# Two-layer sequence trunk: gated LRU with mLSTM, then state-space layer

A Trainium2 kernel in Tile, and a series of changes to it. Each change is traced through the code, then its result is given.

The kernel keeps the activations transposed in SBUF (`acc_t`) and multiplies them with float32 weights split into high and low parts by `load_w`, three matmuls per product in `mm3`. Layer 0 first writes the mLSTM projections to DRAM. It then runs 16 LRU tiles and four attention heads, whose results `outproj` adds into `acc`; layer 1 runs eight groups of state-space heads in the same manner. Secondary work is written as Python generators: `spawn` runs one to its first `yield`, and each `tick` counts all of them down and steps those that reach zero, in the order of the list `gens`. The resulting code order decides which write a read depends on, and the framework derives semaphores, slots and waits from it.

## The inputs

The reference program's inputs, by name, type and shape:

~~~text
x: float32 [1, 512, 2048]
e_norm: float32 [1, 2048]
e_w_in: float32 [1, 2048, 8192]
e_conv_l_w: float32 [1, 4, 2048]
e_conv_l_b: float32 [1, 2048]
e_lru_wa: float32 [1, 16, 128, 128]
e_lru_ba: float32 [1, 2048]
e_lru_wx: float32 [1, 16, 128, 128]
e_lru_bx: float32 [1, 2048]
e_lru_lam: float32 [1, 2048]
e_conv_m_w: float32 [1, 4, 2048]
e_conv_m_b: float32 [1, 2048]
e_w_q: float32 [1, 4, 512, 256]
e_w_k: float32 [1, 4, 512, 256]
e_w_v: float32 [1, 4, 512, 512]
e_w_o: float32 [1, 4, 512, 512]
e_w_if: float32 [1, 4096, 8]
e_b_if: float32 [1, 8]
e_m_norm: float32 [1, 4, 512]
e_w_out: float32 [1, 4096, 2048]
o_norm: float32 [1, 2048]
o_w_in: float32 [1, 2048, 10304]
o_conv_w: float32 [1, 4, 6144]
o_conv_b: float32 [1, 6144]
o_dt_bias: float32 [1, 64]
o_a_log: float32 [1, 64]
o_d_skip: float32 [1, 64]
o_gnorm: float32 [1, 4096]
o_w_out: float32 [1, 4096, 2048]
final_norm: float32 [2048]
~~~

## The kernel

This version passes the check below.

~~~python
from contextlib import ExitStack
import numpy as np
import concourse.bass as bass
import concourse.tile as tile
from concourse import mybir
from concourse._compat import with_exitstack
F32 = mybir.dt.float32
F32R = mybir.dt.float32r
AF = mybir.ActivationFunctionType
ALU = mybir.AluOpType
PSUM = bass.MemoryType.PSUM
DRAM = bass.MemoryType.DRAM
P = 128
S = 512
D = 2048
KD = D // P
EPS = 1e-6
NH = 4
NG = 8
_W = [
    ("e_norm", 16),
    ("ident", 128), ("mask", 128), ("gsel", 36), ("o_norm", 16), ("f_norm", 16),
    ("cl_w", 64), ("cl_b", 16), ("ba", 16), ("bx", 16), ("lam", 16),
    ("cm_w", 64), ("cm_b", 16), ("m_norm", 16), ("b_i", 1), ("b_f", 1),
    ("oc_w", 192), ("oc_b", 48), ("dskip", 32), ("gnorm", 32),
    ("dt_b", 1), ("a_log", 1),
]
OFF = {}
_o = 0
for _n, _c in _W:
    OFF[_n] = (_o, _c)
    _o += _c
NPAR = _o
LAG = dict(P=6, rs=2, late=3, dtr=15, CB=5, xtr=4, st=3, yo=1, att_rs=3, vtr=2, aitr=12, num=4, pr=3)
QS = [(5, 10)] * (NG - 1) + [(3, 6)]
@with_exitstack
def trunk(ctx, tc, x_t, par, w_in0, w_qkvo, w_lru, w_if, w_out0, w_in1, w_out1, out):
    nc = tc.nc
    v, sc, gp, pe = nc.vector, nc.scalar, nc.gpsimd, nc.tensor
    MUL, ADD, SUB, MAX, MIN = ALU.mult, ALU.add, ALU.subtract, ALU.max, ALU.min
    cst = ctx.enter_context(tc.tile_pool(name="cst", bufs=1))
    wp = ctx.enter_context(tc.tile_pool(name="wp", bufs=3))
    pmm = ctx.enter_context(tc.tile_pool(name="pmm", bufs=3, space=PSUM))
    pax = ctx.enter_context(tc.tile_pool(name="pax", bufs=4, space=PSUM))
    pon = ctx.enter_context(tc.tile_pool(name="pon", bufs=1, space=PSUM))
    dr = ctx.enter_context(tc.tile_pool(name="dr", bufs=1, space=DRAM))
    def dma(o, i):
        return nc.sync.dma_start(o, i)
    prm = cst.tile([P, NPAR], F32, name="prm")
    def pc(name, j=0, n=1):
        o = OFF[name][0] + j
        return prm[:, o:o + n]
    ident = pc("ident", 0, 128)
    mask = pc("mask", 0, 128)
    eps = cst.tile([P, 1], F32, name="eps")
    v.memset(eps, EPS)
    ones_r = cst.tile([P, P], F32R, name="ones_r")
    ones = ones_r.bitcast(F32)
    r_bc = cst.tile([P, S], F32, name="r_bc")
    acc_t = cst.tile([P, KD, S], F32, name="acc")
    acc = [acc_t[:, k] for k in range(KD)]
    xh = [cst.tile([P, S], F32R, name=f"xh{k}") for k in range(KD)]
    xl = [cst.tile([P, S], F32R, name=f"xl{k}") for k in range(KD)]
    xpairs = list(zip(xh, xl))
    raws = [cst.tile([P, S + 3], F32, name=f"raw{i}") for i in range(2)]
    for t in raws:
        v.memset(t[:, 0:3], 0.0)
    raw_i = [0]
    def next_raw():
        raw_i[0] += 1
        return raws[raw_i[0] % len(raws)]
    gens = []
    def spawn(g):
        gens.append([0, g])
        step(gens[-1])
    def step(e):
        try:
            e[0] = next(e[1])
        except StopIteration:
            gens.remove(e)
    def tick():
        for e in list(gens):
            e[0] -= 1
            if e[0] <= 0:
                step(e)
    def drain():
        while gens:
            tick()
    def load_w(src, n=512, dst=None):
        with tc.high_priority(offset=3000):
            raw = wp.tile([P, 512], F32, tag="wraw", name="wraw")
            if dst is None:
                hi = wp.tile([P, 512], F32R, tag="whi", name="whi", bufs=4)
                lo = wp.tile([P, 512], F32R, tag="wlo", name="wlo", bufs=4)
            else:
                hi, lo = dst
            nc.sync.dma_start(raw[:, :n], src)
            sc.copy(hi[:, :n], raw[:, :n])
            v.tensor_tensor(lo[:, :n], raw[:, :n], hi[:, :n].bitcast(F32), op=SUB)
        return hi, lo
    def mm3(ps, w, mov, first, last):
        (wh, wl), (mh, ml) = w, mov
        pe.matmul(ps, wh, mh, start=first, stop=False)
        pe.matmul(ps, wh, ml, start=False, stop=False)
        pe.matmul(ps, wl, mh, start=False, stop=last)
    def proj(ps, chunks, mov):
        n = len(mov)
        i = 0
        for c, src in enumerate(chunks):
            hi, lo = load_w(src)
            for kk in range(4):
                ks = slice(kk * P, (kk + 1) * P)
                mm3(ps, (hi[:, ks], lo[:, ks]), mov[i], i == 0, i == n - 1)
                i += 1
            if c < len(chunks) - 1:
                tick()
    def split(hi, lo, src):
        sc.copy(hi, src)
        v.tensor_tensor(lo, src, hi.bitcast(F32), op=SUB)
    def mmt(name="mm"):
        return pmm.tile([P, S], F32, tag="mm", name=name)
    def axt(name="ax"):
        return pax.tile([P, S], F32, tag="ax", name=name)
    def recip(dst, src, w=S):
        for o in range(0, w, P):
            v.reciprocal(dst[:, o:o + P], src[:, o:o + P])
    def rstd(dst, ssq, n):
        hi, lo = st("rh", F32R), st("rl", F32R)
        split(hi, lo, ssq)
        yield LAG["rs"]
        ps = axt("rs")
        pe.matmul(ps, ones_r, hi, start=True, stop=False)
        pe.matmul(ps, ones_r, lo, start=False, stop=True)
        tmp = st("std")
        sc.activation(tmp, ps, AF.Sqrt, bias=eps, scale=1.0 / n)
        recip(dst, tmp)
    def log1p(dst, e, t1, t2):
        v.tensor_scalar(t1, e, 2.0, None, op0=ADD)
        v.reciprocal(t1, t1)
        v.tensor_tensor(t1, e, t1, op=MUL)
        v.tensor_tensor(t2, t1, t1, op=MUL)
        v.tensor_scalar(dst, t2, 1.0 / 15, 1.0 / 13, op0=MUL, op1=ADD)
        for c in (11, 9, 7, 5, 3, 1):
            v.tensor_tensor(dst, dst, t2, op=MUL)
            v.tensor_scalar(dst, dst, 1.0 / c, None, op0=ADD)
        v.scalar_tensor_tensor(dst, t1, 2.0, dst, op0=MUL, op1=MUL)
    def softplus(dst, x, s, t0, t1, t2):
        v.scalar_tensor_tensor(t0, x, -1.0, x, op0=MUL, op1=MAX)
        sc.activation(t0, t0, AF.Exp, scale=-1.0)
        log1p(dst, t0, t1, t2)
        v.tensor_scalar(t0, x, s, 0.0, op0=MUL, op1=MAX)
        v.tensor_tensor(dst, dst, t0, op=ADD)
    def evac(o, a, b, op):
        with tc.high_priority(offset=1000):
            v.tensor_tensor(o, a, b, op=op)
    def conv(dst, raw, w, b):
        sc.activation(dst, raw[:, 3:3 + S], AF.Identity, bias=b, scale=w[:, 3:4])
        for i in range(3):
            v.scalar_tensor_tensor(dst, raw[:, i:i + S], w[:, i:i + 1], dst, op0=MUL, op1=ADD)
    def prenorm(k, norm):
        sc.mul(xh[k], acc[k], pc(norm, k))
        v.scalar_tensor_tensor(xl[k], acc[k], pc(norm, k), xh[k].bitcast(F32), op0=MUL, op1=SUB)
    def sumsq(src, first, ssq, sq, eng=gp):
        if first:
            sc.activation(ssq, src, AF.Square)
        else:
            sc.activation(sq, src, AF.Square)
            eng.tensor_tensor(ssq, ssq, sq, op=ADD)
    def outproj(w_out, g, ys, js, done=None):
        for j in js:
            ps = mmt("po")
            proj(ps, [w_out[j, g]], ys)
            evac(acc[j], acc[j], ps, ADD)
            if done is not None:
                done(j)
            tick()
    def cols(w, j):
        return [w[j, c] for c in range(4)]
    qd = [dr.tile([2, P, S], F32, name=f"qd{h}") for h in range(NH)]
    kd = [dr.tile([2, P, S], F32, name=f"kd{h}") for h in range(NH)]
    vd = [dr.tile([P, 4, S], F32, name=f"vd{h}") for h in range(NH)]
    od = [dr.tile([4, P, S], F32, name=f"od{h}") for h in range(NH)]
    md = dr.tile([2 * NH, S], F32, name="md")
    pL0 = tc.tile_pool(name="L0", bufs=1)
    L0 = pL0.__enter__()
    sp = [L0, 7]
    def st(name="s", dt=F32):
        return sp[0].tile([P, S], dt, tag="s", name=name, bufs=sp[1])
    nlam = L0.tile([P, 16], F32, name="nlam")
    aiT = L0.tile([P, 16], F32, name="aiT")
    ln = [L0.tile([P, 16], F32, name=f"ln{i}") for i in range(3)]
    n0 = OFF["ident"][0]
    dma(prm[:, :n0], par[:, :n0])
    dma(acc_t[:, 0:1], x_t[:, 0:1])
    dma(acc_t[:, 1:2], x_t[:, 1:2])
    for k in range(2, KD, 2):
        dma(acc_t[:, k:k + 2], x_t[:, k:k + 2])
        if k == 4:
            dma(prm[:, n0:], par[:, n0:])
    for k in range(KD):
        prenorm(k, "e_norm")
    v.tensor_scalar(ones_r, mask, 0.0, 1.0, op0=MUL, op1=ADD)
    ssq0 = [st("ssq0"), st("ssq0b")]
    for k in range(KD):
        sumsq(acc[k], k < 2, ssq0[k % 2], None if k < 2 else st("sq"), gp if k % 2 else v)
    def yslot(name):
        return (L0.tile([P, S], F32R, tag="yh", name=name + "h", bufs=8),
                L0.tile([P, S], F32R, tag="yl", name=name + "l", bufs=8))
    pA = tc.tile_pool(name="A", bufs=1)
    PA = pA.__enter__()
    wif = PA.tile([P, 32, 8], F32, name="wif")
    dma(wif, w_if)
    ps_g = pon.tile([P, S], F32, tag="on", name="ps_g")
    v.memset(ps_g, 0.0)
    gcount = [0]
    def gate_mm(kt, rhs):
        for i in range(4):
            pe.matmul(ps_g[32 * i:32 * i + 8, :], wif[:, kt[i]], rhs[i],
                      start=(gcount[0] == 0), stop=(gcount[0] == 7), tile_position=(0, 32 * i))
        gcount[0] += 1
    for h in range(NH):
        xm, xc = [], []
        for t in range(4):
            j = 4 * h + t
            ps = mmt("xm")
            proj(ps, cols(w_in0, 16 + j), xpairs)
            if j == 0:
                v.tensor_tensor(ssq0[0], ssq0[0], ssq0[1], op=ADD)
                spawn(rstd(r_bc, ssq0[0], D))
                drain()
            raw = next_raw()
            evac(raw[:, 3:], ps, r_bc, MUL)
            m = yslot("xm")
            split(m[0], m[1], raw[:, 3:])
            xm.append(m)
            a = st("ca")
            conv(a, raw, pc("cm_w", 4 * j, 4), pc("cm_b", j))
            s = st("cs")
            sc.activation(s, a, AF.Sigmoid)
            v.tensor_tensor(a, a, s, op=MUL)
            c = yslot("xc")
            split(c[0], c[1], a)
            xc.append(c)
            tick()
            if j == 0:
                softplus(nlam, pc("lam", 0, 16), -1.0, *ln)
                v.tensor_scalar(nlam, nlam, -8.0, None, op0=MUL)
        zm = []
        for t in range(4):
            j = 4 * h + t
            ps = mmt("zm")
            proj(ps, cols(w_in0, 48 + j), xpairs)
            z = PA.tile([P, S], F32, tag="zm", name="zm", bufs=4)
            evac(z, ps, r_bc, MUL)
            s = st("zs")
            sc.activation(s, z, AF.Sigmoid)
            v.scalar_tensor_tensor(z, z, pc("m_norm", j), s, op0=MUL, op1=MUL)
            zm.append(z)
            tick()
        def vgen(vt, h, t):
            yield LAG["vtr"]
            pt = axt("vtr")
            for s in range(4):
                pe.transpose(pt[:, s * P:(s + 1) * P], vt[:, s * P:(s + 1) * P], ident)
            vn = PA.tile([P, 4, P], F32, tag="vn", name="vn", bufs=2)
            sc.copy(vn.rearrange("p a b -> p (a b)"), pt)
            dma(vd[h][:, :, t * P:(t + 1) * P], vn)
        def ggen(kt, rhs):
            yield 2
            gate_mm(kt, rhs)
        vts = []
        for t in range(4):
            ps = mmt("v")
            proj(ps, [w_qkvo[h, 4 + t]], xm)
            vt = PA.tile([P, S], F32, tag="vt", name="vt", bufs=5)
            sc.copy(vt, ps)
            vts.append(vt)
            spawn(vgen(vt, h, t))
            tick()
        spawn(ggen([16 + 4 * h + t for t in range(4)], vts))
        for t in range(4):
            ps = mmt("o")
            proj(ps, [w_qkvo[h, 8 + t]], xm)
            s = st("os")
            sc.activation(s, ps, AF.Sigmoid)
            v.tensor_tensor(zm[t], zm[t], s, op=MUL)
            dma(od[h][t], zm[t])
            tick()
        qk = []
        for t in range(4):
            ps = mmt("qk")
            proj(ps, [w_qkvo[h, t]], xc)
            q = PA.tile([P, S], F32, tag="qk", name="qk", bufs=4)
            if t < 2:
                sc.copy(q, ps)
                dma(qd[h][t], q)
            else:
                sc.activation(q, ps, AF.Copy, scale=1.0 / 16)
                dma(kd[h][t - 2], q)
            qk.append(q)
            tick()
        spawn(ggen([2 * h, 2 * h + 1, 8 + 2 * h, 9 + 2 * h], qk))
    def gates():
        g_s = st("gs")
        sc.copy(g_s, ps_g)
        yield 1
        pg = axt("pg")
        pe.matmul(pg[0:36], pc("gsel", 0, 36), g_s, start=True, stop=True)
        g_i, g_f, g_t0, g_t1, g_t2 = [st(f"g{i}")[0:4] for i in range(5)]
        g_G = st("gG")[0:4]
        v.tensor_scalar(g_i, pg[0:4], pc("b_i")[0:4], None, op0=ADD)
        sc.copy(g_f, pg[32:36])
        v.tensor_scalar(g_f, g_f, pc("b_f")[0:4], None, op0=ADD)
        softplus(g_G, g_f, -1.0, g_t0, g_t1, g_t2)
        for c in range(4):
            cs = slice(c * P, (c + 1) * P)
            v.tensor_tensor_scan(g_t0[:, cs], ones[0:4], g_G[:, cs],
                                 0.0 if c == 0 else g_t0[:, c * P - 1:c * P], op0=MUL, op1=ADD)
        v.tensor_tensor(g_i, g_i, g_t0, op=ADD)
        v.tensor_tensor_scan(g_t1, g_i, g_i, 0.0, op0=MAX, op1=MAX)
        v.tensor_tensor(g_t2, g_t0, g_t1, op=SUB)
        sc.activation(g_t2, g_t2, AF.Exp)
        dma(md[0:NH], g_t1)
        dma(md[NH:2 * NH], g_t2)
        yield LAG["aitr"]
        pt = axt("aitr")
        for s in range(4):
            pe.transpose(pt[:, 4 * s:4 * s + 4], g_i[:, s * P:(s + 1) * P], ident[0:4, 0:4])
        sc.copy(aiT, pt[:, 0:16])
    def lru_tile(j, out_y):
        ps = mmt("xl")
        proj(ps, cols(w_in0, j), xpairs)
        raw = next_raw()
        evac(raw[:, 3:], ps, r_bc, MUL)
        xc = PB.tile([P, S], F32, tag="xc", name="xc", bufs=2)
        conv(xc, raw, pc("cl_w", 4 * j, 4), pc("cl_b", j))
        ch = PB.tile([P, S], F32R, tag="ch", name="ch", bufs=1)
        cl = PB.tile([P, S], F32R, tag="cl", name="cl", bufs=1)
        split(ch, cl, xc)
        tick()
        psz = mmt("zl")
        proj(psz, cols(w_in0, 32 + j), xpairs)
        z = PB.tile([P, S], F32, tag="z", name="z", bufs=1)
        evac(z, psz, r_bc, MUL)
        spawn(lru_gates(j, xc, ch, cl, z, out_y))
        tick()
    def lru_gates(j, xc, ch, cl, z, out_y):
        yield LAG["pr"]
        wh, wl = load_w(w_lru[j], 256)
        pr, pi = axt("pr"), axt("pi")
        for b, pg in ((0, pr), (1, pi)):
            ws = slice(b * P, (b + 1) * P)
            mm3(pg, (wh[:, ws], wl[:, ws]), (ch, cl), True, True)
        r = st("r")
        i = st("i")
        s = st("zs")
        sc.activation(r, pr, AF.Sigmoid, bias=pc("ba", j))
        sc.activation(i, pi, AF.Sigmoid, bias=pc("bx", j))
        sc.activation(s, z, AF.Sigmoid)
        v.tensor_tensor(z, z, s, op=MUL)
        v.tensor_tensor(i, i, xc, op=MUL)
        v.tensor_scalar(r, r, nlam[:, j:j + 1], None, op0=MUL)
        a = st("a")
        sc.activation(a, r, AF.Exp)
        sc.activation(r, r, AF.Tanh, scale=-1.0)
        a2 = st("a2")
        sc.activation(a2, a, AF.Square)
        v.scalar_tensor_tensor(r, a2, 1.0, r, op0=ADD, op1=MUL)
        sc.activation(r, r, AF.Sqrt)
        v.tensor_tensor(i, i, r, op=MUL)
        v.tensor_tensor_scan(r, a, i, 0.0, op0=MUL, op1=ADD)
        v.tensor_tensor(r, r, z, op=MUL)
        y = yslot("yl")
        split(y[0], y[1], r)
        out_y.append(y)
    def attention(h, out_y):
        def at(name):
            return PB.tile([P, S], F32, tag="at", name=name, bufs=6)
        q = [at("q") for _ in range(2)]
        k = [at("k") for _ in range(2)]
        for t in range(2):
            dma(q[t], qd[h][t])
            dma(k[t], kd[h][t])
        M, em = at("M"), at("em")
        dma(M, md[h].partition_broadcast(P))
        dma(em, md[NH + h].partition_broadcast(P))
        yield LAG["P"]
        pt = []
        for j in range(4):
            n = S - j * P
            p = PB.tile([P, n], F32, tag=f"P{j}", name="Pt", bufs=1)
            v.tensor_scalar(p, M[:, j * P:], aiT[:, 4 * j + h:4 * j + h + 1], 0.0, op0=SUB, op1=MAX)
            sc.activation(p, p, AF.Exp, scale=-1.0)
            gp.tensor_tensor(p[:, :P], p[:, :P], mask, op=MUL)
            pt.append(p)
        yield 1
        for j in range(4):
            n = S - j * P
            ps = axt("S")
            for t in range(2):
                pe.matmul(ps[:, :n], k[t][:, j * P:(j + 1) * P], q[t][:, j * P:],
                          start=(t == 0), stop=(t == 1))
            v.tensor_tensor(pt[j], pt[j], ps[:, :n], op=MUL)
            if j == 1:
                yield 1
        psum = st("psum")
        sc.copy(psum, pt[0])
        for j in range(1, 4):
            gp.tensor_tensor(psum[:, j * P:], psum[:, j * P:], pt[j], op=ADD)
        yield LAG["num"]
        hs = []
        for t in range(4):
            pn = axt("num")
            V = PB.tile([P, 4, P], F32, tag="V", name="V", bufs=2)
            dma(V, vd[h][:, :, t * P:(t + 1) * P])
            for j in range(4):
                pe.matmul(pn[:, j * P:], V[:, j], pt[j], start=(j == 0), stop=(j == 3))
            if t == 0:
                pd = axt("den")
                pe.matmul(pd, ones, psum, start=True, stop=True)
                ad = st("ad")
                sc.activation(ad, pd, AF.Abs)
                v.tensor_tensor(em, em, ad, op=MAX)
                recip(em, em)
                ssq = st("ssq")
            hh = at("h")
            v.tensor_tensor(hh, pn, em, op=MUL)
            hs.append(hh)
            sumsq(hh, t == 0, ssq, None if t == 0 else st("sq"))
            yield 1
        yield LAG["att_rs"]
        yield from rstd(ssq, ssq, S)
        for t in range(4):
            og = PB.tile([P, S], F32, tag="og", name="og", bufs=1)
            dma(og, od[h][t])
            v.tensor_tensor(og, og, ssq, op=MUL)
            v.tensor_tensor(hs[t], hs[t], og, op=MUL)
            y = yslot("ym")
            split(y[0], y[1], hs[t])
            out_y.append(y)
    drain()
    pA.__exit__(None, None, None)
    pB = tc.tile_pool(name="B", bufs=1)
    PB = pB.__enter__()
    spawn(gates())
    for g in range(4):
        yl, ym = [], []
        for t in range(4):
            lru_tile(4 * g + t, yl)
            if t == 0:
                spawn(attention(g, ym))
        while len(ym) < 4:
            tick()
        ssq1 = st("ssq1") if g == 3 else None
        def last(j):
            prenorm(j, "o_norm")
            sumsq(acc[j], j == 0, ssq1, None if j == 0 else st("sq"))
        outproj(w_out0, 4 + g, ym, range(KD))
        assert len(yl) == 4
        outproj(w_out0, g, yl, range(KD), done=last if g == 3 else None)
    dad = dr.tile([64, S], F32, name="dad")
    ed = dr.tile([64, S], F32, name="ed")
    dcd = dr.tile([64, 2], F32, name="dcd")
    ps = mmt("dt")
    proj(ps, cols(w_in1, 80), xpairs)
    spawn(rstd(r_bc, ssq1, D))
    drain()
    pB.__exit__(None, None, None)
    pL0.__exit__(None, None, None)
    L1 = ctx.enter_context(tc.tile_pool(name="L1", bufs=1))
    sp[0], sp[1] = L1, 6
    def lt(tag, bufs=1, shape=(P, S), dt=F32):
        return L1.tile(list(shape), dt, tag=tag, name=tag, bufs=bufs)
    dasT, dtT, dwT = [lt(n, shape=(P, 4, 64)) for n in ("dasT", "dtT", "dwT")]
    dcb = lt("dcb", shape=(P, 64, 2))
    na = lt("na", shape=(P, 1))[0:64]
    dc = lt("dc", shape=(P, 2))[0:64]
    def dtgen():
        d0 = st("d0")[0:64]
        dt = st("dt")[0:64]
        t0, t1, t2 = st("t0")[0:64], st("t1")[0:64], st("t2")[0:64]
        v.tensor_tensor(d0, ps[0:64], r_bc[0:64], op=MUL)
        v.tensor_scalar(d0, d0, pc("dt_b")[0:64], None, op0=ADD)
        softplus(dt, d0, 1.0, t0, t1, t2)
        sc.activation(na, pc("a_log")[0:64], AF.Exp)
        v.tensor_scalar(na, na, -1.0, None, op0=MUL)
        v.tensor_scalar(t0, dt, na, None, op0=MUL)
        for c in range(4):
            cs = slice(c * P, (c + 1) * P)
            v.tensor_tensor_scan(d0[:, cs], ones[0:64], t0[:, cs], 0.0, op0=MUL, op1=ADD)
            sc.activation(t1[:, cs], d0[:, cs], AF.Exp, scale=-1.0, bias=d0[:, (c + 1) * P - 1:(c + 1) * P])
        dma(dad, d0)
        sc.activation(t2, d0, AF.Exp)
        dma(ed, t2)
        v.tensor_copy(dc, t2.rearrange("p (c l) -> p c l", l=P)[:, 1:3, P - 1])
        dma(dcd, dc)
        dma(dcb.rearrange("p a b -> p (a b)"), dcd.rearrange("a b -> (a b)").partition_broadcast(P))
        v.tensor_tensor(t1, t1, dt, op=MUL)
        yield LAG["dtr"]
        for src, dst in ((d0, dasT), (dt, dtT), (t1, dwT)):
            pt = axt("dtr")
            for c in range(4):
                pe.transpose(pt[:, c * 64:(c + 1) * 64], src[:, c * P:(c + 1) * P], ident[0:64, 0:64])
            sc.copy(dst.rearrange("p a b -> p (a b)"), pt[:, 0:256])
    def yslot1(name):
        return lt("yh", 6, dt=F32R), lt("yl", 6, dt=F32R)
    def xbc(j, dst):
        ps = mmt("xbc")
        proj(ps, cols(w_in1, 32 + j), xpairs)
        raw = next_raw()
        evac(raw[:, 3:], ps, r_bc, MUL)
        conv(dst, raw, pc("oc_w", 4 * j, 4), pc("oc_b", j))
        s = st("xs")
        sc.activation(s, dst, AF.Sigmoid)
        v.tensor_tensor(dst, dst, s, op=MUL)
    def bcgen(G):
        Bt, Ct = G["Bt"], G["Ct"]
        CB, Bn = lt("CB", shape=(P, 4, P)), lt("Bn", shape=(P, 3 * P))
        G["CB"], G["Bn"] = CB, Bn
        yield LAG["CB"]
        ps = axt("CB")
        for c in range(4):
            cs = slice(c * P, (c + 1) * P)
            pe.matmul(ps[:, cs], Bt[:, cs], Ct[:, cs], start=True, stop=True)
        v.tensor_tensor(CB, ps.rearrange("p (c l) -> p c l", l=P),
                        mask.unsqueeze(1).to_broadcast([P, 4, P]), op=MUL)
        ps = axt("Btr")
        for c in range(3):
            cs = slice(c * P, (c + 1) * P)
            pe.transpose(ps[:, cs], Bt[:, cs], ident)
        sc.copy(Bn, ps[:, :3 * P])
    def pair(G, t, xs):
        Ct, CB, Bn = G["Ct"], G["CB"], G["Bn"]
        j = 4 * G["g"] + t
        h0 = 2 * j
        pts = []
        dabs = []
        for e in range(2):
            dab = lt("dab", 2)
            dma(dab, dad[h0 + e].partition_broadcast(P))
            dabs.append(dab)
        E = lt("E", 1)
        dma(E[0:64], ed[h0].partition_broadcast(64))
        dma(E[64:128], ed[h0 + 1].partition_broadcast(64))
        yield LAG["xtr"]
        ps = axt("xtr")
        for c in range(4):
            cs = slice(c * P, (c + 1) * P)
            pe.transpose(ps[:, cs], xs[:, cs], ident)
        p4 = ps.rearrange("p (c h d) -> p c h d", h=2, d=64)
        xdt = lt("xdt", 2, (P, 4, P))
        xw = lt("xw", 2, (P, 3, P))
        v.tensor_tensor(xw.rearrange("p c (h d) -> p c h d", d=64), p4[:, 0:3],
                        dwT[:, 0:3, h0:h0 + 2].unsqueeze(3).to_broadcast([P, 3, 2, 64]), op=MUL)
        v.tensor_tensor(xdt.rearrange("p c (h d) -> p c h d", d=64), p4,
                        dtT[:, :, h0:h0 + 2].unsqueeze(3).to_broadcast([P, 4, 2, 64]), op=MUL)
        for e in range(2):
            pt = lt("Pt", 2, (P, 4, P))
            for c in range(4):
                v.tensor_scalar(pt[:, c], dabs[e][:, c * P:(c + 1) * P], dasT[:, c, h0 + e:h0 + e + 1], 0.0,
                                op0=SUB, op1=MIN)
            sc.activation(pt, pt, AF.Exp)
            v.tensor_tensor(pt, pt, CB, op=MUL)
            pts.append(pt)
        yield LAG["st"]
        pst = axt("st")
        for c in range(3):
            cs = slice(c * P, (c + 1) * P)
            pe.matmul(pst[:, cs], Bn[:, cs], xw[:, c], start=True, stop=True)
        Sx = lt("Sx", 1, (P, 3, P))
        sc.copy(Sx[:, 0], pst[:, 0:P])
        for c in (1, 2):
            v.tensor_tensor(Sx[:, c].rearrange("p (h d) -> p h d", d=64),
                            Sx[:, c - 1].rearrange("p (h d) -> p h d", d=64),
                            dcb[:, h0:h0 + 2, c - 1].unsqueeze(2).to_broadcast([P, 2, 64]), op=MUL)
            v.tensor_tensor(Sx[:, c], Sx[:, c], pst[:, c * P:(c + 1) * P], op=ADD)
        pd = axt("yd")
        for c in range(4):
            for e in range(2):
                pe.matmul(pd[e * 64:(e + 1) * 64, c * P:(c + 1) * P], xdt[:, c, e * 64:(e + 1) * 64],
                          pts[e][:, c], start=True, stop=True)
        v.scalar_tensor_tensor(xs, xs, pc("dskip", j), pd, op0=MUL, op1=ADD)
        yield LAG["yo"]
        po = axt("yo")
        for c in range(1, 4):
            cs = slice(c * P, (c + 1) * P)
            pe.matmul(po[:, cs], Sx[:, c - 1], Ct[:, cs], start=True, stop=True)
        v.tensor_tensor(E[:, P:], E[:, P:], po[:, P:], op=MUL)
        v.tensor_tensor(xs[:, P:], xs[:, P:], E[:, P:], op=ADD)
        G["y"][t] = xs
    def ztile(G, t):
        j = 4 * G["g"] + t
        ps = mmt("z")
        proj(ps, cols(w_in1, j), xpairs)
        z = lt("z", 1)
        evac(z, ps, r_bc, MUL)
        s = st("zs")
        sc.activation(s, z, AF.Sigmoid)
        v.tensor_tensor(z, z, s, op=MUL)
        def fin():
            while G["y"][t] is None:
                yield 1
            y = G["y"][t]
            v.tensor_tensor(y, y, z, op=MUL)
            if t == 0:
                G["ssq"] = lt("ssq")
            sumsq(y, t == 0, G["ssq"], None if t == 0 else st("sq"))
            G["n"] += 1
        spawn(fin())
    def late(G):
        while G["n"] < 4:
            yield 1
        yield LAG["late"] if G["g"] < NG - 1 else 1
        ssq = G["ssq"]
        yield from rstd(ssq, ssq, S)
        for t in range(4):
            y = G["y"][t]
            v.scalar_tensor_tensor(y, y, pc("gnorm", 4 * G["g"] + t), ssq, op0=MUL, op1=MUL)
            if G["g"] == NG - 1 and t >= 2:
                p = xpairs[KD - 4 + t]
            else:
                p = yslot1("y")
            split(p[0], p[1], y)
            G["out"].append(p)
    spawn(dtgen())
    prev = None
    for g in range(NG):
        G = dict(g=g, y=[None] * 4, n=0, out=[])
        G["Bt"], G["Ct"] = lt("Bt"), lt("Ct")
        xbc(32 + g, G["Bt"])
        tick()
        xbc(40 + g, G["Ct"])
        spawn(bcgen(G))
        tick()
        def q(lo, hi):
            if prev is not None and hi > lo:
                assert len(prev["out"]) == 4
                outproj(w_out1, prev["g"], prev["out"], range(lo, hi))
        for t in range(4):
            xs = lt("xs", 5)
            xbc(4 * g + t, xs)
            spawn(pair(G, t, xs))
            tick()
            if t == 1:
                q(0, QS[g][0])
        for t in range(4):
            ztile(G, t)
            tick()
            if t == 1:
                q(*QS[g])
        spawn(late(G))
        q(QS[g][1], KD)
        prev = G
    drain()
    wl = [load_w(w_out1[j, NG - 1], dst=xpairs[j] if j < KD - 2 else None) for j in range(KD)]
    H = S // 2
    for hf in range(2):
        hs = slice(hf * H, (hf + 1) * H)
        ssq = st("ssq2")[:, :H]
        for j in range(KD):
            pst = mmt("po")
            for kk in range(4):
                ks = slice(kk * P, (kk + 1) * P)
                y = prev["out"][kk]
                mm3(pst[:, :H], (wl[j][0][:, ks], wl[j][1][:, ks]), (y[0][:, hs], y[1][:, hs]), kk == 0, kk == 3)
            a = acc[j][:, hs]
            evac(a, a, pst[:, :H], ADD)
            sumsq(a, j == 0, ssq, None if j == 0 else st("sq")[:, :H])
            sc.mul(a, a, pc("f_norm", j))
        r = r_bc[:, hs]
        ps = axt("rs")
        pe.matmul(ps[:, :H], ones, ssq, start=True, stop=True)
        std = st("std")[:, :H]
        sc.activation(std, ps[:, :H], AF.Sqrt, bias=eps, scale=1.0 / D)
        recip(r, std, H)
        for j in range(KD):
            a = acc[j][:, hs]
            (gp if j in (2, 3, 6, 7, 11) else v).tensor_tensor(a, a, r, op=MUL)
            if j % 4 == 3:
                dma(out[hf, :, j - 3:j + 1], acc_t[:, j - 3:j + 1, hs])
def _cm(vec):
    return np.ascontiguousarray(vec.reshape(-1, P).T)
def _wpack(w, nch):
    k, n = w.shape
    return np.ascontiguousarray(
        w.reshape(nch, 4, P, n // P, P).transpose(3, 0, 2, 1, 4)).reshape(n // P, nch, P, 4 * P)
def _taps(w):
    t, c = w.shape
    return np.ascontiguousarray(w.reshape(t, c // P, P).transpose(2, 1, 0)).reshape(P, -1)
def _col(vec, at=0):
    o = np.zeros((P, 1), np.float32)
    o[at:at + vec.shape[0], 0] = vec
    return o
def _pack(i):
    i = {k: np.asarray(a) for k, a in i.items()}
    gsel = np.zeros((P, 36), np.float32)
    for b in range(4):
        for c in range(2 * NH):
            gsel[32 * b + c, c if c < NH else 32 + c - NH] = 1.0
    par = {
        "ident": np.eye(P, dtype=np.float32),
        "mask": np.triu(np.ones((P, P), np.float32)),
        "gsel": gsel,
        "e_norm": _cm(i["e_norm"][0]), "o_norm": _cm(i["o_norm"][0]), "f_norm": _cm(i["final_norm"]),
        "cl_w": _taps(i["e_conv_l_w"][0]), "cl_b": _cm(i["e_conv_l_b"][0]),
        "ba": _cm(i["e_lru_ba"][0]), "bx": _cm(i["e_lru_bx"][0]), "lam": _cm(i["e_lru_lam"][0]),
        "cm_w": _taps(i["e_conv_m_w"][0]), "cm_b": _cm(i["e_conv_m_b"][0]),
        "m_norm": _cm(i["e_m_norm"][0].reshape(-1)),
        "b_i": _col(i["e_b_if"][0, :NH]), "b_f": _col(i["e_b_if"][0, NH:]),
        "oc_w": _taps(i["o_conv_w"][0]), "oc_b": _cm(i["o_conv_b"][0]),
        "dskip": _cm(np.repeat(i["o_d_skip"][0], 64)), "gnorm": _cm(i["o_gnorm"][0]),
        "dt_b": _col(i["o_dt_bias"][0]), "a_log": _col(i["o_a_log"][0]),
    }
    par = np.concatenate([par[n] for n, _ in _W], axis=1)
    w_if = i["e_w_if"][0].reshape(32, P, 2 * NH).transpose(1, 0, 2)
    qkvo = np.stack([
        np.concatenate([_wpack(i[n][0, h], 1)[:, 0] for n in ("e_w_q", "e_w_k", "e_w_v", "e_w_o")])
        for h in range(NH)])
    w1 = i["o_w_in"][0]
    w1 = np.concatenate([w1, np.zeros((D, 64), np.float32)], axis=1)
    return {
        "x_t": np.ascontiguousarray(i["x"][0].T.reshape(KD, P, S).transpose(1, 0, 2)),
        "par": np.ascontiguousarray(par),
        "w_in0": _wpack(i["e_w_in"][0], 4),
        "w_qkvo": np.ascontiguousarray(qkvo),
        "w_lru": np.concatenate([i["e_lru_wa"][0], i["e_lru_wx"][0]], axis=2),
        "w_if": np.ascontiguousarray(w_if),
        "w_out0": _wpack(i["e_w_out"][0], 8),
        "w_in1": _wpack(w1, 4),
        "w_out1": _wpack(i["o_w_out"][0], 8),
    }
def kernel(**inputs):
    import concourse.bacc as bacc
    from concourse.bass_utils import run_bass_kernel_spmd
    packed = _pack(inputs)
    nc = bacc.Bacc("TRN2", target_bir_lowering=False, num_devices=1)
    arrays, args = {}, []
    for name, a in packed.items():
        arrays[f"in_{name}_dram"] = a
        args.append(nc.dram_tensor(f"in_{name}_dram", a.shape, F32, kind="ExternalInput").ap())
    args.append(nc.dram_tensor("out_0_dram", (2, P, KD, S // 2), F32, kind="ExternalOutput").ap())
    with tile.TileContext(nc) as tc:
        trunk(tc, *args)
    r = run_bass_kernel_spmd(nc, [arrays], core_ids=[0])
    o = r.results[0]["out_0_dram"]
    return np.ascontiguousarray(o.transpose(0, 3, 2, 1)).reshape(1, S, D)
~~~

## The check

Each version is built for the chip and then run in the instruction-level simulator with its race detector on. The run must end, and the outputs must be finite and agree with the reference within bounds. A version can fail by a data race (a PSUM bank conflict among them), a semaphore race, a deadlock, NaN or inf, wrong values, a read of memory that it has not written, or a refusal by the build. The simulator fills memory that was never written with NaN and refuses most reads of bytes that still belong to an earlier tile. Tile gives a tile its slot at its first write; tiles of one tag take their slots in the order in which the code first writes them, while other ready work may be reordered; a deadlock over slots is found when the kernel is built.

## Change 1, to the kernel above

~~~diff
--- before.py
+++ after.py
@@ -31,7 +31,7 @@
     OFF[_n] = (_o, _c)
     _o += _c
 NPAR = _o
-LAG = dict(P=6, rs=2, late=3, dtr=15, CB=5, xtr=4, st=3, yo=1, att_rs=3, vtr=2, aitr=12, num=4, pr=3)
+LAG = dict(P=2, rs=2, late=3, dtr=15, CB=5, xtr=4, st=3, yo=1, att_rs=3, vtr=2, aitr=12, num=5, pr=3)
 QS = [(5, 10)] * (NG - 1) + [(3, 6)]
 @with_exitstack
 def trunk(ctx, tc, x_t, par, w_in0, w_qkvo, w_lru, w_if, w_out0, w_in1, w_out1, out):
@@ -300,6 +300,7 @@
             qk.append(q)
             tick()
         spawn(ggen([2 * h, 2 * h + 1, 8 + 2 * h, 9 + 2 * h], qk))
+    ready = []
     def gates():
         g_s = st("gs")
         sc.copy(g_s, ps_g)
@@ -322,11 +323,13 @@
         sc.activation(g_t2, g_t2, AF.Exp)
         dma(md[0:NH], g_t1)
         dma(md[NH:2 * NH], g_t2)
+        ready.append(True)
         yield LAG["aitr"]
         pt = axt("aitr")
         for s in range(4):
             pe.transpose(pt[:, 4 * s:4 * s + 4], g_i[:, s * P:(s + 1) * P], ident[0:4, 0:4])
         sc.copy(aiT, pt[:, 0:16])
+        ready.append(True)
     def lru_tile(j, out_y):
         ps = mmt("xl")
         proj(ps, cols(w_in0, j), xpairs)
@@ -381,10 +384,14 @@
         for t in range(2):
             dma(q[t], qd[h][t])
             dma(k[t], kd[h][t])
+        while not ready:
+            yield 1
         M, em = at("M"), at("em")
         dma(M, md[h].partition_broadcast(P))
         dma(em, md[NH + h].partition_broadcast(P))
         yield LAG["P"]
+        while len(ready) < 2:
+            yield 1
         pt = []
         for j in range(4):
             n = S - j * P
@@ -443,21 +450,26 @@
     pB = tc.tile_pool(name="B", bufs=1)
     PB = pB.__enter__()
     spawn(gates())
+    pend = None
     for g in range(4):
         yl, ym = [], []
+        spawn(attention(g, ym))
         for t in range(4):
             lru_tile(4 * g + t, yl)
-            if t == 0:
-                spawn(attention(g, ym))
-        while len(ym) < 4:
-            tick()
-        ssq1 = st("ssq1") if g == 3 else None
-        def last(j):
-            prenorm(j, "o_norm")
-            sumsq(acc[j], j == 0, ssq1, None if j == 0 else st("sq"))
-        outproj(w_out0, 4 + g, ym, range(KD))
-        assert len(yl) == 4
-        outproj(w_out0, g, yl, range(KD), done=last if g == 3 else None)
+            if t == 0 and pend is not None:
+                assert len(pend[0]) == 4 and len(pend[1]) == 4
+                outproj(w_out0, g - 1, pend[0], range(KD))
+                outproj(w_out0, 3 + g, pend[1], range(KD))
+        pend = (yl, ym)
+    while len(ym) < 4:
+        tick()
+    outproj(w_out0, 7, ym, range(KD))
+    assert len(yl) == 4
+    ssq1 = st("ssq1")
+    def last(j):
+        prenorm(j, "o_norm")
+        sumsq(acc[j], j == 0, ssq1, None if j == 0 else st("sq"))
+    outproj(w_out0, 3, yl, range(KD), done=last)
     dad = dr.tile([64, S], F32, name="dad")
     ed = dr.tile([64, S], F32, name="ed")
     dcd = dr.tile([64, 2], F32, name="dcd")
@@ -502,6 +514,7 @@
             for c in range(4):
                 pe.transpose(pt[:, c * 64:(c + 1) * 64], src[:, c * P:(c + 1) * P], ident[0:64, 0:64])
             sc.copy(dst.rearrange("p a b -> p (a b)"), pt[:, 0:256])
+        ready.append(True)
     def yslot1(name):
         return lt("yh", 6, dt=F32R), lt("yl", 6, dt=F32R)
     def xbc(j, dst):
@@ -529,6 +542,7 @@
             cs = slice(c * P, (c + 1) * P)
             pe.transpose(ps[:, cs], Bt[:, cs], ident)
         sc.copy(Bn, ps[:, :3 * P])
+        G["bc"] = True
     def pair(G, t, xs):
         Ct, CB, Bn = G["Ct"], G["CB"], G["Bn"]
         j = 4 * G["g"] + t
@@ -543,6 +557,7 @@
         dma(E[0:64], ed[h0].partition_broadcast(64))
         dma(E[64:128], ed[h0 + 1].partition_broadcast(64))
         yield LAG["xtr"]
+        assert G["bc"] and len(ready) == 3
         ps = axt("xtr")
         for c in range(4):
             cs = slice(c * P, (c + 1) * P)
@@ -625,7 +640,7 @@
     spawn(dtgen())
     prev = None
     for g in range(NG):
-        G = dict(g=g, y=[None] * 4, n=0, out=[])
+        G = dict(g=g, bc=False, y=[None] * 4, n=0, out=[])
         G["Bt"], G["Ct"] = lt("Bt"), lt("Ct")
         xbc(32 + g, G["Bt"])
         tick()
~~~

The two outproj calls of groups 0 to 2 move to after the next group's first lru_tile, attention is spawned before that tile with waits on a new list ready, P and num change, and pair gains an assertion. Two things are to be checked: whether every new yh and yl slot can be granted while pend is still to be read, and whether md and aiT are written before attention reads them.

`pend` holds 4 + 4 pairs, which is all eight `yh` and all eight `yl` slots. One `lru_tile` makes 8 ticks, and its `lru_gates` steps on the second tick after it. The ninth pair, from tile 4g, is therefore written on tick 10 of the group, after j = 1 of the first `outproj`; attention's four follow on tick 18, after j = 9. These five wait: four take the slots of `pend[0]` after j = 15, the fifth one of `pend[1]` after the second call. Both calls take only `wraw`, `whi`, `wlo` and `mm` tiles and update `acc`. A waiting `split` keeps its source, an `s` or `at` tile, which neither call takes, so the reads of `pend` go on and free the slots.

`gates` stands before attention in `gens`. On tick 1 it writes `md` and appends; attention then leaves `while not ready` and loads `M` and `em`. Resumed on tick 3, attention loops on `len(ready) < 2` until tick 13, when `gates` has copied `aiT`. Later groups find both entries.

The first `pair` resumes on layer-1 tick 15, after `bcgen` (12) and after `dtgen`, which is earlier in `gens`, so its assertion holds.

Verdict: it passes the check.

Result: the version passed the check.

## Change 2, to the kernel above

~~~diff
--- before.py
+++ after.py
@@ -31,7 +31,7 @@
     OFF[_n] = (_o, _c)
     _o += _c
 NPAR = _o
-LAG = dict(P=6, rs=2, late=3, dtr=15, CB=5, xtr=4, st=3, yo=1, att_rs=3, vtr=2, aitr=12, num=4, pr=3)
+LAG = dict(P=4, rs=2, late=3, dtr=15, CB=5, xtr=4, st=3, yo=1, att_rs=3, vtr=2, aitr=12, num=4, pr=3)
 QS = [(5, 10)] * (NG - 1) + [(3, 6)]
 @with_exitstack
 def trunk(ctx, tc, x_t, par, w_in0, w_qkvo, w_lru, w_if, w_out0, w_in1, w_out1, out):
@@ -300,6 +300,7 @@
             qk.append(q)
             tick()
         spawn(ggen([2 * h, 2 * h + 1, 8 + 2 * h, 9 + 2 * h], qk))
+    ready = []
     def gates():
         g_s = st("gs")
         sc.copy(g_s, ps_g)
@@ -322,11 +323,13 @@
         sc.activation(g_t2, g_t2, AF.Exp)
         dma(md[0:NH], g_t1)
         dma(md[NH:2 * NH], g_t2)
+        ready.append(True)
         yield LAG["aitr"]
         pt = axt("aitr")
         for s in range(4):
             pe.transpose(pt[:, 4 * s:4 * s + 4], g_i[:, s * P:(s + 1) * P], ident[0:4, 0:4])
         sc.copy(aiT, pt[:, 0:16])
+        ready.append(True)
     def lru_tile(j, out_y):
         ps = mmt("xl")
         proj(ps, cols(w_in0, j), xpairs)
@@ -381,10 +384,14 @@
         for t in range(2):
             dma(q[t], qd[h][t])
             dma(k[t], kd[h][t])
+        while not ready:
+            yield 1
         M, em = at("M"), at("em")
         dma(M, md[h].partition_broadcast(P))
         dma(em, md[NH + h].partition_broadcast(P))
         yield LAG["P"]
+        while not ready:
+            yield 1
         pt = []
         for j in range(4):
             n = S - j * P
@@ -446,9 +453,9 @@
     for g in range(4):
         yl, ym = [], []
         for t in range(4):
-            lru_tile(4 * g + t, yl)
             if t == 0:
                 spawn(attention(g, ym))
+            lru_tile(4 * g + t, yl)
         while len(ym) < 4:
             tick()
         ssq1 = st("ssq1") if g == 3 else None
~~~

Attention is spawned before the group's first lru_tile, P becomes 4, gates appends to ready after the md writes and again after aiT, and attention tests ready at two points. Two things are to be checked: whether md is written before attention loads M and em, and whether aiT is written in code before attention's v.tensor_scalar reads it in the first group.

When attention is spawned, `gates` stands at its `yield 1` and `ready` is empty, so attention stops at the first `while not ready`. Both step on tick 1, inside `lru_tile(0)`. `gates` is earlier in `gens`: it writes `g_t1` and `g_t2` to `md`, appends to `ready` and yields 12. Attention then loads `M` and `em`, so `md` is written before it is read.

From tick 1, `LAG["aitr"]` = 12 puts `sc.copy(aiT, pt[:, 0:16])` on tick 13. Attention yields P = 4 and resumes on tick 5. Its second test is again `while not ready`, and the list already holds the entry appended for `md`, so the loop body never runs.

The `v.tensor_scalar` that reads `aiT[:, 4 * j + h:4 * j + h + 1]` thus stands in the code eight ticks before the only write of `aiT`. A read placed ahead of the write takes no dependency on it, so the Vector engine reads bytes of `aiT` that no instruction has written. On a chip the subtraction from `M` would use whatever lay there.

Verdict: it reads memory that it has not written, or goes out of bounds.

Result: the version read memory that it had not written, or went out of bounds.

~~~text
RuntimeError: Attempt to read data for sbuf tensor aiT_135 (id: 46) accessed memory that's uninitialized
~~~

## Change 3, on top of change 1

~~~diff
--- before.py
+++ after.py
@@ -31,7 +31,7 @@
     OFF[_n] = (_o, _c)
     _o += _c
 NPAR = _o
-LAG = dict(P=2, rs=2, late=3, dtr=15, CB=5, xtr=4, st=3, yo=1, att_rs=3, vtr=2, aitr=12, num=5, pr=3)
+LAG = dict(P=4, rs=2, late=3, dtr=15, CB=5, xtr=4, st=3, yo=1, att_rs=3, vtr=2, aitr=12, num=4, pr=3)
 QS = [(5, 10)] * (NG - 1) + [(3, 6)]
 @with_exitstack
 def trunk(ctx, tc, x_t, par, w_in0, w_qkvo, w_lru, w_if, w_out0, w_in1, w_out1, out):
~~~

Two entries of LAG change: P goes from 2 to 4 and num from 5 to 4, which moves the stages of attention relative to lru_gates and outproj. Two things are to be checked: whether attention has appended four pairs to ym before the assertion on pend, and whether the s and ax slots suffice where attention's num stage and lru_gates fall on the same tick.

In groups 1 to 3 attention steps on ticks 4, 5 and 6, then with num=4 on 10 to 13, and on 14, 17 and 19, where its four pairs are appended. In group 0 it loops on `len(ready) < 2` until tick 13 and appends on tick 28. Group 0 has 32 ticks and the later ones 64, while the assertion comes after tick 8 of the next group. The last `lru_gates` of a group has appended on tick 2 of the next group, so both lists hold four.

On tick 10 attention precedes `lru_gates` in `gens`. `pn` and `pd` take two `ax` slots, `pr` and `pi` the other two, which is four of four. `psum` and `ad` are last read within attention's step, so `ssq` with `r`, `i`, `s`, `a`, `a2` makes 6 of seven `s` slots.

The tightest tick is 26 of group 0: `ssq`, `rh`, `rl`, `r`, `i`, `s`, `a` fill seven. `a2` takes the slot of `s`, whose last read, `v.tensor_tensor(z, z, s, op=MUL)`, stands before `a` and waits on none of these tiles' release.

Verdict: it passes the check.

Result: the version passed the check.

## Change 4, to the kernel above

~~~diff
--- before.py
+++ after.py
@@ -31,7 +31,7 @@
     OFF[_n] = (_o, _c)
     _o += _c
 NPAR = _o
-LAG = dict(P=6, rs=2, late=3, dtr=15, CB=5, xtr=4, st=3, yo=1, att_rs=3, vtr=2, aitr=12, num=4, pr=3)
+LAG = dict(P=4, rs=2, late=3, dtr=15, CB=5, xtr=4, st=3, yo=1, att_rs=3, vtr=2, aitr=12, num=4, pr=3)
 QS = [(5, 10)] * (NG - 1) + [(3, 6)]
 @with_exitstack
 def trunk(ctx, tc, x_t, par, w_in0, w_qkvo, w_lru, w_if, w_out0, w_in1, w_out1, out):
@@ -300,6 +300,7 @@
             qk.append(q)
             tick()
         spawn(ggen([2 * h, 2 * h + 1, 8 + 2 * h, 9 + 2 * h], qk))
+    ready = []
     def gates():
         g_s = st("gs")
         sc.copy(g_s, ps_g)
@@ -327,6 +328,7 @@
         for s in range(4):
             pe.transpose(pt[:, 4 * s:4 * s + 4], g_i[:, s * P:(s + 1) * P], ident[0:4, 0:4])
         sc.copy(aiT, pt[:, 0:16])
+        ready.append(True)
     def lru_tile(j, out_y):
         ps = mmt("xl")
         proj(ps, cols(w_in0, j), xpairs)
@@ -385,6 +387,8 @@
         dma(M, md[h].partition_broadcast(P))
         dma(em, md[NH + h].partition_broadcast(P))
         yield LAG["P"]
+        while not ready:
+            yield 1
         pt = []
         for j in range(4):
             n = S - j * P
@@ -446,9 +450,9 @@
     for g in range(4):
         yl, ym = [], []
         for t in range(4):
-            lru_tile(4 * g + t, yl)
             if t == 0:
                 spawn(attention(g, ym))
+            lru_tile(4 * g + t, yl)
         while len(ym) < 4:
             tick()
         ssq1 = st("ssq1") if g == 3 else None
@@ -529,6 +533,7 @@
             cs = slice(c * P, (c + 1) * P)
             pe.transpose(ps[:, cs], Bt[:, cs], ident)
         sc.copy(Bn, ps[:, :3 * P])
+        G["bc"] = True
     def pair(G, t, xs):
         Ct, CB, Bn = G["Ct"], G["CB"], G["Bn"]
         j = 4 * G["g"] + t
~~~

Attention is spawned before the group's first lru_tile, P becomes 4, gates appends to ready after writing aiT, attention waits on ready after its P yield, and bcgen sets G["bc"]. Two things are to be checked: whether aiT is written before attention's v.tensor_scalar reads it, and whether gates' writes to md precede attention's loads of M and em in the first group.

`gates` steps on tick 1 and, after `LAG["aitr"]` = 12, copies `aiT` on tick 13 and appends to `ready`. Attention resumes on tick 4 and loops in `while not ready`, one tick at a time. On tick 13 `gates`, earlier in `gens`, steps first, and attention then falls through to its `v.tensor_scalar`. `aiT` is written before it is read.

Between the loads of `q` and `k` and the loads of `M` and `em` attention has no `yield`. Its spawn therefore places `dma(M, md[h].partition_broadcast(P))` and the load of `em` in the code at once. In group 0 this happens before the first tick, when `gates` has done only `sc.copy(g_s, ps_g)` and stands at `yield 1`. `dma(md[0:NH], g_t1)` and `dma(md[NH:2 * NH], g_t2)` follow on tick 1.

Dependencies follow code order, so these loads wait for no write of `md`; the writes come after them. Rows 0 and 4 of `md` are fetched before anything has stored to them, so the loads of `M` and `em` read, for 128 partitions, the NaN of unwritten DRAM.

Verdict: it produces NaN or inf.

Result: the version produced NaN or inf.

~~~text
NonfiniteError: md_130 has 65536 nan elements, 100%
~~~

## Change 5, on top of change 1

~~~diff
--- before.py
+++ after.py
@@ -530,7 +530,7 @@
         Bt, Ct = G["Bt"], G["Ct"]
         CB, Bn = lt("CB", shape=(P, 4, P)), lt("Bn", shape=(P, 3 * P))
         G["CB"], G["Bn"] = CB, Bn
-        yield LAG["CB"]
+        yield 3
         ps = axt("CB")
         for c in range(4):
             cs = slice(c * P, (c + 1) * P)
@@ -542,7 +542,6 @@
             cs = slice(c * P, (c + 1) * P)
             pe.transpose(ps[:, cs], Bt[:, cs], ident)
         sc.copy(Bn, ps[:, :3 * P])
-        G["bc"] = True
     def pair(G, t, xs):
         Ct, CB, Bn = G["Ct"], G["CB"], G["Bn"]
         j = 4 * G["g"] + t
@@ -556,8 +555,7 @@
         E = lt("E", 1)
         dma(E[0:64], ed[h0].partition_broadcast(64))
         dma(E[64:128], ed[h0 + 1].partition_broadcast(64))
-        yield LAG["xtr"]
-        assert G["bc"] and len(ready) == 3
+        yield 3
         ps = axt("xtr")
         for c in range(4):
             cs = slice(c * P, (c + 1) * P)
@@ -577,7 +575,7 @@
             sc.activation(pt, pt, AF.Exp)
             v.tensor_tensor(pt, pt, CB, op=MUL)
             pts.append(pt)
-        yield LAG["st"]
+        yield 2
         pst = axt("st")
         for c in range(3):
             cs = slice(c * P, (c + 1) * P)
@@ -595,7 +593,7 @@
                 pe.matmul(pd[e * 64:(e + 1) * 64, c * P:(c + 1) * P], xdt[:, c, e * 64:(e + 1) * 64],
                           pts[e][:, c], start=True, stop=True)
         v.scalar_tensor_tensor(xs, xs, pc("dskip", j), pd, op0=MUL, op1=ADD)
-        yield LAG["yo"]
+        yield 1
         po = axt("yo")
         for c in range(1, 4):
             cs = slice(c * P, (c + 1) * P)
~~~

Fixed yields of 3, 3, 2 and 1 replace LAG["CB"], LAG["xtr"], LAG["st"] and LAG["yo"], and the assertion in pair and the setting of G["bc"] in bcgen are removed. Two things are to be checked: whether dtgen writes dasT, dtT and dwT before the first pair reads them, and whether bcgen writes CB and Bn before that group's pair calls read them.

`spawn(dtgen())` stops at `yield LAG["dtr"]` = 15, so `dasT`, `dtT` and `dwT` are written on tick 15 of layer 1. The two `xbc` calls for `Bt` and `Ct` with their ticks make 8, and the `xbc` for t = 0 makes 3. The first `pair` is spawned after tick 11 and, with `yield 3`, resumes on tick 14. Its reads of all three tiles stand in the code one tick ahead of the writes and take no dependency on them. The products with `dwT` and `dtT` come first in the code but need the transposes of `xs`. The `v.tensor_scalar` on `dasT` needs only `dab` besides, so it can go ahead of them and read `dasT` first. `L1` is opened after `pL0.__exit__` and reuses the space of `L0`, so the bytes read still belong to one of its tiles.

`bcgen` is spawned after tick 7 and writes `CB` and `Bn` on tick 10, four ticks before the first `pair` resumes. Every group repeats that spacing, so this place holds. On a chip the stale bytes would enter the decay of the first pair.

Verdict: it reads memory that it has not written, or goes out of bounds.

Result: the version read memory that it had not written, or went out of bounds.

~~~text
RuntimeError: Attempt to read data for sbuf tensor dasT_10685 (id: 1976) accessed memory that's potentially conflicting with
  - nlam_134 (line 189, id: 45)
~~~
